# A change to a kernel

A Trainium2 kernel in raw Bass. Each change is traced through the code before it is run; then its result is given, and at the end why.

## The inputs

From the reference program:

~~~python
D_MODEL = 1024
BATCH = 1
SEQ = 256
DEPTH = 1
DEC_BATCH = 8
DEC_SEQ = 16
PAST_LEN = 128
CHUNK = 64
ATT_HEADS = 16
ATT_HEAD_DIM = 64
ATT_KV_HEADS = 4
ATT_WIDTH = ATT_HEADS * ATT_HEAD_DIM
KV_WIDTH = ATT_KV_HEADS * ATT_HEAD_DIM
IDX_HEADS = 4
IDX_DIM = 64
TOPK_MAX = 256
Q_BLOCK = 128
ROPE_THETA = 500000.0
ROPE_FRACTION = 4
SSM_D_INNER = 2 * D_MODEL
SSM_HEAD_DIM = 64
SSM_HEADS = SSM_D_INNER // SSM_HEAD_DIM
SSM_GROUPS = 4
SSM_D_STATE = 128
CONV_WIDTH = 4
CONV_DIM = SSM_D_INNER + 2 * SSM_GROUPS * SSM_D_STATE
N_BRANCHES = 2
IN_SPLITS = (ATT_WIDTH, KV_WIDTH, KV_WIDTH, IDX_HEADS * IDX_DIM, IDX_DIM, IDX_HEADS,
             SSM_D_INNER, CONV_DIM, SSM_HEADS, N_BRANCHES * D_MODEL)
IN_DIM = sum(IN_SPLITS)
PEER_HEADS = 8
PEER_NKEYS = 128
PEER_EXPERTS = PEER_NKEYS * PEER_NKEYS
PEER_QDIM = 256
PEER_TOPK = 16
PEER_BLOCK = 256
DN_ALPHA = (2.0 * DEPTH) ** 0.25
DN_BETA = (8.0 * DEPTH) ** -0.25
LN_EPS = 1e-5
RMS_EPS = 1e-5
NEG_INF = -1e30
~~~

The reference program's inputs, by name, type and shape:

~~~text
x_prompt: float32 [1, 256, 1024]
x_sample: float32 [8, 16, 1024]
cache_k: float32 [1, 8, 128, 4, 64]
cache_v: float32 [1, 8, 128, 4, 64]
cache_kidx: float32 [1, 8, 128, 64]
state_conv: float32 [1, 8, 3, 3072]
state_ssm: float32 [1, 8, 32, 64, 128]
w_in: float32 [1, 1024, 9060]
b_gate: float32 [1, 2048]
conv_w: float32 [1, 4, 3072]
conv_b: float32 [1, 3072]
dt_bias: float32 [1, 32]
a_log: float32 [1, 32]
d_skip: float32 [1, 32]
ssm_norm_w: float32 [1, 2048]
w_attn_br: float32 [1, 1024, 1024]
w_ssm_br: float32 [1, 2048, 1024]
w_out: float32 [1, 1024, 1024]
ln1_g: float32 [1, 1024]
ln1_b: float32 [1, 1024]
peer_wq: float32 [1, 1024, 2048]
peer_keys1: float32 [1, 128, 128]
peer_keys2: float32 [1, 128, 128]
peer_u: float32 [1, 16384, 1024]
peer_v: float32 [1, 16384, 1024]
ln2_g: float32 [1, 1024]
ln2_b: float32 [1, 1024]
~~~

## The kernel

This version passes the check below. Parts that the changes do not touch are left out, as marked.

~~~python
from contextlib import ExitStack, contextmanager
import numpy as np
import concourse.bass as bass
from concourse import mybir
from concourse.alu_op_type import AluOpType as ALU
ACT = mybir.ActivationFunctionType
F32 = mybir.dt.float32
U32 = mybir.dt.uint32
AX_X = mybir.AxisListType.X
ds = bass.ds
P = 128
D = 1024
KC = D // P
TILES = 3
TOK = TILES * P
SEQ, DEC_B, DEC_S, PAST = 256, 8, 16, 128
HEADS, HD, KVH, REP = 16, 64, 4, 4
IH = 4
CHUNK = 64
TOPK_P, TOPK_S = 64, 36
DI, SH, G, N = 2048, 32, 4, 128
CONV, CW = 3072, 4
CC = CONV // P
PH, NK, PTOP = 8, 128, 16
ALPHA = 2.0 ** 0.25
EPS = 1e-5
NEG = -1e30
GONE = -3e38
LOG_SCALE = HD ** -0.5
O_K, O_V, O_QI, O_KI, O_WI = 1024, 1280, 1536, 1792, 1856
O_Z = 1860
O_XBC = O_Z + DI
O_DT = O_XBC + CONV
O_GATE = O_DT + SH
SEG = DEC_S + CW - 1
ROWS = DEC_B * (CW - 1) + CW + 1
VR, SR = 4, 2
WB = 2
RING = 3
SLOTS = RING * WB
BLOCKS = PH * PTOP // WB
TOTAL = TILES * BLOCKS
TICKS = TOTAL + 2
PARTS = 4
PART = BLOCKS // PARTS
DIAGS = 4
EARLY, CONVS, HALF = 2, CC // 4, KC // 2
LATE = 8
STATES, SOON = 8, 6
FILLS = 8
FILL_AT = dict(dt=(2,), keys=(1,), item1=(1,), item2=(1, 0))
TICKS_AT = dict(dt=(0,), z=(1, 0), gates=(1, 0), xbt=(2,), y=(2, 1), late=(2, 1), last=(2,))
LN2_AT = {2 * BLOCKS + 12: 0, 2 * BLOCKS + 24: 1}
TILE = (2, 0, 1)
# ... lines 55 to 96 left out
    def __init__(self, tick, limit, places):
        self.tick, self.limit, self.places, self.n, self.seen = tick, limit, places, 0, []
    def run(self, times):
        for _ in range(times):
            if self.n < self.limit:
                self.tick(self.n)
                self.n += 1
    def at(self, place):
        share = self.places(place)
        self.run(share[self.seen.count(place) % len(share)])
        self.seen.append(place)
def tick_places(place):
    return TICKS_AT.get(place, (1,))
def fill_places(place):
    return FILL_AT.get(place, (0,))
class Count:
    def __init__(self, sem, start=0, step=1):
        self.sem, self.n, self.step = sem, start, step
    def give(self, ins):
        ins.then_inc(self.sem, self.step)
        self.n += 1
        return ins
    def take(self, eng):
        self.n += 1
        eng.wait_ge(self.sem, self.n * self.step)
    def upto(self, eng):
        eng.wait_ge(self.sem, self.n * self.step)
class Own:
    def __init__(self, eng, sem):
        self.eng, self.step = eng, Count(sem)
        self.last = self.step
    def __call__(self, ins, signal=None):
        self.last = self.step if signal is None else signal
        return self.last.give(ins)
    def settle(self):
        self.last.upto(self.eng)
class Pass:
    def __init__(self, n):
        self.n, self.t, self.streams, self.first = n, TILE[n], TILE[n] == 2, n == 0
        self.nrow = DEC_B * (CW - 1) if self.streams else CW - 1
        self.raw = DEC_B * SEG if self.streams else CW - 1 + P
        self.keys = 2 * P if self.t else P
def build(nc, a, out, where):
    ctx = ExitStack()
    with ctx:
        def sb(name, words, dt=F32):
            return ctx.enter_context(nc.sbuf_tensor(name, [P, words], dt))
        def sem(name):
            return ctx.enter_context(nc.semaphore(name))
        cst = sb("cst", a["table"].shape[1])
        def const(name):
            at, shape = where[name]
            v = cst[:, at:at + int(np.prod(shape))]
            if len(shape) == 2:
                v = v.rearrange("p (a b) -> p a b", a=shape[0])
            return v
# ... lines 153 to 163 left out
        LAY, CARRY, PEER = 18688, 3656, 2 * SLOTS * D
        KEPT = TILES * D + 2 * TILES * P + 256 + P + DIAGS * WB * 64 + 512
        BIG = sb("BIG", LAY + CARRY + PEER + KEPT)
        big = [0]
        def take(words):
            v = BIG[:, big[0]:big[0] + words]
            big[0] += words
            return v
        xT = take(KC * P).rearrange("p (k t) -> p k t", k=KC)
        C, YD, B, Z, GX, W = take(CC * P), take(3584), take(2048), take(2048), take(2048), take(4864)
# ... lines 174 to 180 left out
        H = [take(D) for _ in range(TILES)]
# ... lines 182 to 185 left out
        diag = take(DIAGS * WB * 64).rearrange("p (j n) -> p j n", j=DIAGS * WB)
        bgrow = take(512)
        xc = C.rearrange("p (c t) -> p c t", c=CC)
        yTv = C[:, 0:2048].rearrange("p (k t) -> p k t", k=16)
        sc, cand = C[:, 0:2048], C[:, 2048:3072]
        ya, attnT, xbt = YD[:, 0:D], YD[:, D:2 * D].rearrange("p (k t) -> p k t", k=KC), YD[:, D:D + 2560]
        tails, qp = YD[:, 0:3072], YD[:, 0:2048]
        qkv = y = B
        x2, ln2 = B[:, D:2 * D], B.rearrange("p (a n) -> p a n", a=2)
        qT = Z.rearrange("p (c t) -> p c t", c=16)
# ... lines 196 to 201 left out
        def lay(q):
# ... lines 203 to 217 left out
            if q.streams:
                big[0] = zone + 4672
                q.kc = take(2048).rearrange("p (b n) -> p b n", b=DEC_B)
                q.kic = take(512).rearrange("p (b n) -> p b n", b=DEC_B)
                q.vc = take(2048).rearrange("p (b n) -> p b n", b=DEC_B)
            spot = big[0]
            q.lm = [take(1024).rearrange("p (r s) -> p r s", r=REP) for _ in range(2)]
            q.PT = take(1024).rearrange("p (h r t) -> p h r t", h=2, r=REP)
            if q.streams:
                q.qm = take(512).rearrange("p (r t) -> p r t", r=REP)
                q.tail = take(CC * q.nrow).rearrange("p (c j) -> p c j", c=CC)
                far = [take(D) for _ in range(2)]
                q.keys2 = take(256).rearrange("p (a n) -> p a n", a=2)
                assert big[0] <= LAY + CARRY + PEER
                big[0] = spot
# ... lines 233 to 242 left out
            if q.streams:
                q.CTm = [take(256).rearrange("p (a t) -> p a t", a=2) for _ in range(2)]
                q.Bm = [take(256).rearrange("p (a n) -> p a n", a=2) for _ in range(2)]
                q.pT = take(4096).rearrange("p (b n) -> p b n", b=DEC_B)
                q.sst = [v.rearrange("p (b n) -> p b n", b=DEC_B)
                         for v in [W[:, k * D:(k + 1) * D] for k in range(4)] + far + [take(D), take(D)]]
                assert big[0] <= zone + 13440
            else:
                assert big[0] <= LAY
        passes = [Pass(n) for n in range(TILES)]
        for q in passes:
            lay(q)
        room = [None]
        def tiny(words, dt=F32):
            r = room[0]
            v = r[0][:, r[1]:r[1] + words]
            r[1] += words
            assert r[1] <= r[0].shape[1], r[1]
            return v if dt is F32 else v.bitcast(dt)
# ... lines 262 to 279 left out
        psum = [ctx.enter_context(nc.psum_tensor(f"bank{i}", [P, 512], F32)) for i in range(8)]
        acc = psum[6:8]
        const_in, rows_in, par_in, wdt_in, bg_in = (sem(s) for s in ("const_in", "rows_in", "par_in", "wdt_in", "bg_in"))
        w_in_sem = [sem(f"wbuf{i}_loaded") for i in range(4)]
        vb_filled, vb_drained = sem("v_bank_filled"), sem("v_bank_drained")
        sb_filled, sb_drained = sem("s_bank_filled"), sem("s_bank_drained")
        dve_step = sem("dve_step")
        fill_done, fill_kept = sem("sample_fill_done"), sem("sample_fill_kept")
        conv_done, silu_done, tails_ready = sem("conv_done"), sem("silu_done"), sem("tails_ready")
        rope_done, cache_in = sem("rope_done"), sem("cache_in")
        x_in, tails_out, kv_out, x2_in, ln1_in = ([sem(f"{s}{n}") for n in range(TILES)]
                                                  for s in ("x_in", "tails_out", "kv_out", "x2_in", "ln1_in"))
        max_ready, exp_done, probs_ready = sem("max_ready"), sem("exp_done"), sem("probs_ready")
        dt_e, dt_v = sem("dt_steps_by_act"), sem("dt_steps_by_dve")
        a_ready, sum_ready, ex_ready = sem("a_ready"), sem("sums_ready"), sem("decays_ready")
        gates_ready = sem("gates_ready")
        seg_ready, seg_exp, mt_ready = sem("seg_ready"), sem("seg_exp"), sem("mt_ready")
        old_in = [sem(f"old_state{k}_in") for k in range(STATES)]
        new_ready, new_out = sem("new_state_ready"), [sem(f"new_state{k}_out") for k in range(STATES)]
        pso_out = sem("prompt_state_out")
        y_done = sem("tile_y_done")
# ... lines 301 to 303 left out
        var1_ready, root1_ready, h_ready = sem("var1_ready"), sem("root1_ready"), sem("h_ready")
        keys_in, score_e, score_v = sem("keys_in"), sem("ts_shifted"), sem("ts_exp")
        idx_ready = sem("idx_ready")
        u_in = [sem(f"u_in{j}") for j in range(SLOTS)]
# ... lines 308 to 310 left out
        var2_ready, root2_ready, y_out_ready, y_out = (sem(s) for s in ("var2_ready", "root2_ready", "y_out_ready", "y_out"))
        before, nv, ns = {}, 0, 0
        for q in passes:
            n, s, t = q.n, q.streams, q.t
            ssd_v = 1 + G * 4 + G * (t > 0) + G * (t < 2) + 64 * s
            ssd_s = 5 + (33 if s else 4 * (t == 1))
            for name, v, w in [("x", 0, 2), ("conv", 0, CONVS), ("rows", 3 * q.first, 0), ("dt", 0, 1), ("qkv", 0, 4),
                               ("z", 0, 8 * (not q.first)), ("tails", 0, 6 * (t != 0)),
                               ("attention", 3 + KVH * 3, 2 + 5 * s + 3 * KVH), ("ya", 2, 0), ("ssd", ssd_v, ssd_s),
                               ("yT", 0, 4), ("ym", 2, 0), ("mixedT", 0, 2), ("out", 2, 0), ("hT", 0, 2), ("keysT", 0, int(q.first)),
                               ("wq", 2, 10), ("end", 0, 0)]:
                before[n, name] = (nv, ns)
                nv, ns = nv + v, ns + w
        items = [KVH] + list(range(KVH))
        block = ctx.enter_context(nc.Block())
        places = []
        @block.sync
        def _(sp):
            def load_x(q, dst, done):
                src = a["x_sample"].rearrange("b s n -> (b s) n") if q.streams else a["x_prompt"][0][q.t * P:(q.t + 1) * P]
                sp.dma_start(dst, src).then_inc(done, 16)
            def wtile(w, at, n=512):
                return w[:, at:at + n].rearrange("(k p) n -> p k n", p=P)
            w_in = a["w_in"][0]
            free = [None] * 4
            count, halves = [0], [0]
            def load(source, released):
                for h in range(2):
                    b = count[0] % 4
                    count[0] += 1
                    if free[b] is not None:
                        sp.wait_ge(*free[b])
                    sp.dma_start(wbuf[b], source[:, HALF * h:HALF * h + HALF, :]).then_inc(w_in_sem[b], 16)
                    if h == 1 and released is not None:
                        free[b] = released
                    else:
                        halves[0] += 1
                        free[b] = (half_used, halves[0])
            def load_wide(w, at, released):
                source = wtile(w, at, 2 * 512)
                for h in range(4):
                    b = count[0] % 4
                    count[0] += 1
                    if free[b] is not None:
                        sp.wait_ge(*free[b])
                    sp.dma_start(wide[b], source[:, 2 * h:2 * h + 2, :]).then_inc(w_in_sem[b], 16)
                    if h == 3 and released is not None:
                        free[b] = released
                    else:
                        halves[0] += 1
                        free[b] = (half_used, halves[0])
            old = a["state_ssm"][0].rearrange("b (c h) q n -> c (h q) b n", h=2)
            new = out["s_ssm"][0].rearrange("b (c h) q n -> c (h q) b n", h=2)
            def old_state(c):
                sp.dma_start(passes[0].sst[c % STATES], old[c]).then_inc(old_in[c % STATES], 16)
            def store_new_rows(q):
                t = q.t
                if t != 0:
                    sp.wait_ge(sb_drained, SR + before[q.n, "attention"][1])
                    dst = out["s_conv"][0].rearrange("b j n -> (b j) n") if t == 2 else out["p_conv"][0, 0]
                    sp.dma_start(dst, tails[0:q.nrow, :]).then_inc(tails_out[q.n], 16)
                sp.wait_ge(rope_done, q.n + 1)
                for name, o, n in (("k", O_K, 256), ("v", O_V, 256), ("kidx", O_KI, 64)):
                    if t < 2:
                        dst = out["p_" + name][0, 0, t * P:(t + 1) * P]
                        dst = dst.rearrange("s v n -> s (v n)") if n == 256 else dst
                    else:
                        dst = out["s_" + name][0]
                        dst = dst.rearrange("b s v n -> (b s) (v n)") if n == 256 else dst.rearrange("b s n -> (b s) n")
                    sp.dma_start(dst, qkv[:, o:o + n]).then_inc(kv_out[q.n], 16)
            sp.dma_start(ident, a["table"][:, 0:P]).then_inc(const_in, 16)
            load_x(passes[0], x1, x_in[0])
            for q in passes:
                n = q.n
                at = {name: before[n, name] for name in ("conv", "qkv", "z", "ya", "ym", "out", "wq")}
                for i in range(CONVS // 2):
                    load_wide(w_in, O_XBC + 1024 * i, (sb_filled, at["conv"][1] + 2 * i + 2))
                    if q.first and i == 0:
                        sp.dma_start(rowsin[0:24, :], a["state_conv"][0].rearrange("b j n -> (b j) n")).then_inc(rows_in, 16)
                        sp.dma_start(rowsin[24:28, :], a["conv_w"][0]).then_inc(rows_in, 16)
                        sp.dma_start(rowsin[28:29, :], a["conv_b"]).then_inc(rows_in, 16)
                        sp.dma_start(normin[0:16, :], a["ssm_norm_w"][0].rearrange("(c p) -> c p", p=P)).then_inc(rows_in, 16)
                    if q.first and i == 2:
                        sp.dma_start(cst[:, P:], a["table"][:, P:]).then_inc(const_in, 16)
                for j in range(2):
                    load_wide(w_in, 1024 * j, (sb_filled, at["qkv"][1] + 2 * j + 2))
                if q.first:
                    sp.dma_start(q.kc, a["cache_k"][0].rearrange("b s v n -> s b (v n)")).then_inc(cache_in, 16)
                    sp.dma_start(q.kic, a["cache_kidx"][0].rearrange("b s n -> s b n")).then_inc(cache_in, 16)
                    sp.dma_start(q.vc, a["cache_v"][0].rearrange("b s v n -> s b (v n)")).then_inc(cache_in, 16)
                    sp.dma_start(bgrow[0:4, :], a["b_gate"][0].rearrange("(r n) -> r n", n=512)).then_inc(bg_in, 16)
                    sp.dma_start(q.keys2[:, 0, :], a["peer_keys1"][0]).then_inc(keys_in, 16)
                    sp.dma_start(q.keys2[:, 1, :], a["peer_keys2"][0]).then_inc(keys_in, 16)
                for j in range(8 if q.first else 0):
                    if j == 2:
                        for c in range(SOON):
                            old_state(c)
                        store_new_rows(q)
                    load(wtile(w_in, O_Z + 512 * j if j < 4 else O_GATE + 512 * (j - 4)), (fill_done, j + 1))
                for j in range(0 if q.first else 4):
                    load_wide(w_in, O_Z + 1024 * j if j < 2 else O_GATE + 1024 * (j - 2), (sb_filled, at["z"][1] + 2 * j + 2))
                load_wide(a["w_attn_br"][0], 0, (vb_filled, at["ya"][0] + 2))
                if not q.first:
                    store_new_rows(q)
                for b in range(2):
                    load_wide(a["w_ssm_br"][0][D * b:D * (b + 1)], 0, (vb_filled, at["ym"][0] + 2) if b else None)
                    if b:
                        continue
                    if q.first:
                        sp.wait_ge(vb_filled, before[n, "ssd"][0])
                        for c in range(SOON, STATES):
                            old_state(c)
                        for c in range(16):
                            sp.wait_ge(new_ready, 2 * (c + 1))
                            sp.dma_start(new[c], q.sst[c % STATES]).then_inc(new_out[c % STATES], 16)
                            if 1 <= c and c - 1 + STATES < 16:
                                k = (c - 1) % STATES
                                sp.wait_ge(new_out[k], 16 * ((c - 1) // STATES + 1))
                                old_state(c - 1 + STATES)
                        for k in range(STATES):
                            sp.wait_ge(new_out[k], 16 * (16 // STATES))
                    if q.t == 1:
                        sp.wait_ge(sb_drained, SR + before[n, "yT"][1])
                        sp.dma_start(out["p_ssm"][0, 0].rearrange("(c h) q n -> (h q) c n", h=2),
                                     pso.rearrange("p (c n) -> p c n", c=16)).then_inc(pso_out, 16)
                    sp.wait_ge(y_done, n + 1)
                    for k, name in enumerate(("ln1_g", "ln1_b")):
                        sp.dma_start(ln1[:, k, :], a[name][0].partition_broadcast(P)).then_inc(ln1_in[n], 16)
                    sp.wait_ge(sb_filled, before[n, "ym"][1])
                    load_x(q, x2, x2_in[n])
                load_wide(a["w_out"][0], 0, (vb_filled, at["out"][0] + 2))
                if n + 1 < TILES:
                    sp.wait_ge(mixed_ready, 2 * (n + 1))
                    load_x(passes[n + 1], x1, x_in[n + 1])
                for j in range(4):
                    load(wtile(a["peer_wq"][0], 512 * j), (sb_filled, at["wq"][1] + (1, 3, 5, 6)[j]))
            sp.wait_ge(h_ready, TILES)
            for i, name in enumerate(("ln2_g", "ln2_b")):
                sp.dma_start(ln2[:, i, :], a[name][0].partition_broadcast(P)).then_inc(ln2_in, 16)
            for n, t in enumerate(TILE):
                dst = out["y_sample"].rearrange("b s n -> (b s) n") if t == 2 else out["y_prompt"][0][t * P:(t + 1) * P]
                sp.wait_ge(y_out_ready, n + 1)
                sp.dma_start(dst, yout[n]).then_inc(y_out, 16)
            sp.wait_ge(pso_out, 16)
            for q in passes:
                sp.wait_ge(kv_out[q.n], 16 * 3)
                if q.t:
                    sp.wait_ge(tails_out[q.n], 16)
            sp.wait_ge(y_out, 16 * TILES)
        @block.gpsimd
        def _(pool):
            for i, name in enumerate(("dt_bias", "a_log", "d_skip")):
                pool.dma_start(headp[:, i * SH:(i + 1) * SH], a[name][0].partition_broadcast(P)).then_inc(par_in, 16)
            pool.dma_start(wdt, a["w_in"][0][:, O_DT:O_DT + SH].rearrange("(k p) n -> p k n", p=P)).then_inc(wdt_in, 16)
            table_u, table_v = a["peer_u"][0], a["peer_v"][0]
            def gather(table, slot, col, done):
                pool.indirect_dma_start(slot, None, table, bass.IndirectOffsetOnAxis(ap=eidx[:, col:col + 1], axis=0)).then_inc(done, 16)
            for b in range(TICKS):
                if b < TOTAL:
                    if b % PART == 0:
                        pool.wait_ge(idx_ready, b // PART + 1)
                    for j in range(WB):
                        if b >= RING:
                            pool.wait_ge(dot_done, WB * (b - RING) + j + 1)
                        k = b % RING * WB + j
                        gather(table_u, uslot[k], WB * b + j, u_in[k])
                c = b - 1
                if 0 <= c < TOTAL:
                    for j in range(WB):
                        if c >= RING:
                            pool.wait_ge(v_used, WB * (c - RING) + j + 1)
                        k = c % RING * WB + j
                        gather(table_v, vslot[k], WB * c + j, v_in[k])
        @block.tensor
        def _(pe):
            vf, vd = Count(vb_filled), Count(vb_drained)
            sf, sd = Count(sb_filled), Count(sb_drained)
            loaded = [Count(s, step=16) for s in w_in_sem]
            tile_at = [0]
            mm = nc.tensor.matmul
            def expert_rows(b, j):
                k = b % RING * WB + j
                pe.wait_ge(v_in[k], 16 * (b // RING + 1))
                dg = diag[:, b % DIAGS * WB + j, :]
                for i in range(2):
                    rows = slice(64 * i, 64 * i + 64)
                    for half in range(2):
                        last = mm(acc[i][64 * half:64 * half + 64, :], dg[rows, :],
                                  vslot[k][rows, 512 * half:512 * half + 512], start=False, stop=False, skip_group_check=True)
                last.then_inc(v_used, 1)
            def open_sums():
                for i in range(2):
                    mm(acc[i][:, :], zero, cst[:, 0:512], start=True, stop=False, skip_group_check=True)
            def close_sums():
                for i in range(2):
                    end = mm(acc[i][:, :], zero, cst[:, 0:512], start=False, stop=True, skip_group_check=True)
                end.then_inc(acc_full, 1)
# ... lines 508 to 523 left out
            def weights(view=wbuf):
                b = tile_at[0] % 4
                tile_at[0] += 1
                loaded[b].take(pe)
                return view[b]
            def row_tile(dst, lhs, first=True, end=True):
                for h in range(2):
                    w = weights()
                    for k in range(HALF):
                        last = mm(dst[:, :], lhs[:, HALF * h + k, :], w[:, k, :], start=(first and h + k == 0),
                                  stop=(end and h == 1 and k == HALF - 1))
                    if h == 0 or not end:
                        last.then_inc(half_used, 1)
                return last
            def gate_bias(dst, j):
                mm(dst[:, :], ident[0:4, j:j + 1].to_broadcast([4, P]), bgrow[0:4, :], start=True, stop=False)
            def in_tile(dst, j):
                if j >= 4:
                    gate_bias(dst, j - 4)
                return row_tile(dst, xT, j < 4)
            def wide_tile(lhs, ring, bank, middle, bias=None, dsts=None, end=True):
                first = dsts is None
                dsts = [] if first else dsts
                for h in range(4):
                    w = weights(wide)
                    for c in range(2):
# ... lines 550 to 553 left out
                        for k in range(2):
                            last = mm(dsts[c][:, :], lhs[:, 2 * h + k, :], w[:, k, 512 * c:512 * c + 512],
                                      start=(first and bias is None and h + k == 0), stop=(end and h == 3 and k == 1))
                        if end and h == 3:
                            last.then_inc(ring.sem, 1)
                    if h < 3 or not end:
                        last.then_inc(half_used, 1)
                    if h == 1 and middle is not None:
                        middle()
                if end:
                    ring.n += 2
                return dsts
            def fill(k):
                if k >= FILLS:
                    return
                if k >= 2:
                    pe.wait_ge(fill_kept, k - 1)
                if k == 4:
                    pe.wait_ge(bg_in, 16)
                in_tile(psum[6 + k % 2], k).then_inc(fill_done, 1)
            fills = Steps(fill, FILLS + 1, fill_places)
            def vbank(ahead=0):
                vd.take(pe)
                return psum[(vf.n + ahead) % VR]
            def sbank(ahead=0):
                sd.take(pe)
                return psum[VR + (sf.n + ahead) % SR]
            def v_written():
                pe.wait_ge(vb_drained, VR + vf.n)
            def s_written():
                pe.wait_ge(sb_drained, SR + sf.n)
            def turn(dst, src, ids):
                return nc.tensor.transpose(dst, src, ids)
            def rows_to_T(src, quarter):
                dst = sbank()
                for i in range(4):
                    last = turn(dst[:, i * P:(i + 1) * P], src[:, (4 * quarter + i) * P:(4 * quarter + i + 1) * P], ident)
                sf.give(last)
            def x_to_T(q):
                pe.wait_ge(x_in[q.n], 16)
                if q.first:
                    pe.wait_ge(const_in, 16)
                for half in range(2):
                    rows_to_T(x1, half)
            def conv_wide(i, middle):
# ... lines 599 to 601 left out
                for h in range(4):
                    w = weights(wide)
                    for c in range(2):
                        if len(dsts) <= c:
                            dsts.append(sbank(c))
                        for k in range(2):
                            for j in range(4):
                                last = mm(dsts[c][:, j * P:(j + 1) * P], w[:, k, (4 * c + j) * P:(4 * c + j + 1) * P],
                                          xT[:, 2 * h + k, :], start=(h + k + j == 0), stop=(h == 3 and k == 1),
                                          skip_group_check=True)
                        if h == 3:
                            last.then_inc(sb_filled, 1)
                    if h < 3:
                        last.then_inc(half_used, 1)
# ... lines 616 to 618 left out
            def mixer(q):
                t = q.t
                step = fills.at if q.first else steps.at
                def phase(name):
                    assert (vf.n, sf.n) == before[q.n, name], (name, vf.n, sf.n, before[q.n, name])
                def product(lhs, ring, bank):
                    ring.give(row_tile(bank(), lhs))
# ... lines 626 to 647 left out
                sf.give(last)
                phase("qkv")
                for _ in range(2):
                    wide_tile(xT, sf, sbank, lambda: step("qkv"))
                    step("qkv")
                phase("z")
                if not q.first:
# ... lines 655 to 658 left out
                step("dt")
                phase("tails")
                if t != 0:
                    if q.streams:
                        pe.wait_ge(tails_ready, 1)
                    for c in range(6):
                        dst = sbank()
                        for i in range(4):
                            src = q.tail[:, 4 * c + i, :] if q.streams else q.xraw[:, 4 * c + i, P:P + 3]
                            last = turn(dst[0:q.nrow, i * P:(i + 1) * P], src, ident)
                        sf.give(last)
                step("tails")
                phase("attention")
                pe.wait_ge(rope_done, q.n + 1)
                dst = sbank()
                for v in range(KVH):
# ... lines 675 to 678 left out
                if q.streams:
                    pe.wait_ge(cache_in, 16 * 3)
                    for v in range(5):
                        dst = sbank()
# ... lines 683 to 689 left out
                def turn_q(o):
                    dst = vbank()
                    for r in range(REP):
                        for half in range(2 if q.streams else 1):
                            last = mm(dst[64 * half:64 * half + 64, r * P:(r + 1) * P],
                                      qkv[:, o + r * HD:o + (r + 1) * HD], ident, start=True, stop=True)
                    vf.give(last)
# ... lines 697 to 709 left out
                def turn_probs(v):
                    n = q.n * KVH + v
                    pe.wait_ge(probs_ready, n + 1)
                    lm = q.lm[n % 2]
                    for half in range(2):
                        dst = sbank()
                        for r in range(REP):
                            if half == 0 or t > 0:
                                last = turn(dst[:, r * P:(r + 1) * P], lm[:, r, half * P:(half + 1) * P], ident)
                            elif r == 0:
                                last = turn(dst[:, 0:P], lm[:, 0, 0:P], ident)
                        sf.give(last)
# ... lines 722 to 783 left out
                def decays(g):
                    dst = vbank()
                    vf.give(mm(dst[:, 0:P], xc[:, 16 + g, :], xc[:, 20 + g, :], start=True, stop=True))
                    for half in range(2):
                        dst = vbank()
                        for i in range(4):
                            hh = g * 8 + half * 4 + i
                            last = mm(dst[:, i * P:(i + 1) * P], av[:, hh:hh + 1].to_broadcast([P, P]),
                                      tri[:, t // 2, :], start=True, stop=True)
                        vf.give(last)
                decays(0)
                for g in range(G):
# ... lines 796 to 800 left out
                    if t == 2:
                        for c in range(4 * g, 4 * g + 4):
                            pe.wait_ge(old_in[c % STATES], 16 * (c // STATES + 1))
                            for half in range(2):
                                dst = sbank()
# ... lines 806 to 865 left out
                if q.first:
                    pe.wait_ge(keys_in, 32)
                    dst = sbank()
                    for i in range(2):
# ... lines 870 to 872 left out
                def scores(quarters, ring, bank):
                    s_written()
                    for quarter in quarters:
                        rows_to_T(qp, quarter)
                    s_written()
                    for quarter in quarters:
                        dst = bank()
                        for i in range(4):
                            last = mm(dst[:, i * P:(i + 1) * P], qT[:, 4 * quarter + i, :], keysT[:, i % 2, :],
                                      start=True, stop=True)
                        ring.give(last)
# ... lines 884 to 912 left out
        def _(act):
            sf, sd = Count(sb_filled), Count(sb_drained, start=SR)
            act.sem_inc(sb_drained, SR)
            def bank():
                k = sf.n % SR
                sf.take(act)
                return psum[VR + k]
            def f(o, i, func=ACT.Copy, **kw):
                return nc.scalar.activation(o, i, func, **kw)
            def root(n, which, ready, done):
                mv, rs = norms[which][1:]
                act.wait_ge(ready, n + 1)
                f(rs[:, 0:1], mv[:, 1:2], ACT.Sqrt, bias=eps).then_inc(done, 1)
# ... lines 926 to 939 left out
            def kept(j):
                return (Z if j < 4 else GX)[:, j % 4 * 512:j % 4 * 512 + 512]
            def fill(k):
                k -= 1
                if 0 <= k < FILLS:
                    act.wait_ge(fill_done, k + 1)
                    f(kept(k), psum[6 + k % 2][:, :]).then_inc(fill_kept, 1)
            fills = Steps(fill, FILLS + 1, fill_places)
            def exp_scores(n, part):
                act.wait_ge(score_e, PARTS * n + part + 1)
                v = ts16[:, 2 * part:2 * part + 2, :]
                f(v, v, ACT.Exp).then_inc(score_v, 1)
            def keep_T(half):
                src = bank()
                sd.give(f(xT[:, 4 * half:4 * half + 4, :], src[:, :].rearrange("p (k s) -> p k s", k=4)))
            def conv_tile(q, i):
                src, c = bank(), slice(4 * i, 4 * i + 4)
                if q.streams:
                    for k in range(4):
                        last = f(q.xraw[:, 4 * i + k, :].rearrange("p (b s) -> p b s", b=DEC_B)[:, :, 3:SEG],
                                 src[:, k * P:(k + 1) * P].rearrange("p (b s) -> p b s", b=DEC_B))
                    sd.give(last)
                else:
                    sd.give(f(q.xraw[:, c, 3:3 + P], src[:, :].rearrange("p (c t) -> p c t", c=4)))
            def mixer(q):
# ... lines 965 to 988 left out
                def time_steps():
                    act.wait_ge(dt_v, 2 * q.n + 1)
                    if q.first:
                        f(negA, headp[:, SH:2 * SH], ACT.Exp)
                    f(dtu, dta, ACT.Exp, scale=-1.0).then_inc(dt_e, 1)
                    act.wait_ge(dt_v, 2 * q.n + 2)
                    f(dtw, dtw, ACT.Ln).then_inc(dt_e, 1)
                    act.wait_ge(conv_done, CC * (q.n + 1))
                    f(C, C, ACT.Silu).then_inc(silu_done, 1)
                def glu():
                    f(Z, Z, ACT.Silu)
                    f(GX, GX, ACT.Sigmoid).then_inc(gates_ready, 1)
# ... lines 1001 to 1028 left out
                def exps(v):
                    n = q.n * KVH + v
                    act.wait_ge(max_ready, n + 1)
                    for r in range(REP):
                        o = 4 * (n % 2) + r
                        row = q.lm[n % 2][:, r, 0:q.keys]
                        last = f(row, row, ACT.Exp, scale=LOG_SCALE, bias=nmx[:, o:o + 1], accum_out=sums[:, o:o + 1])
                    last.then_inc(exp_done, 1)
                def keep_probs():
                    for half in range(2):
                        src = bank()
                        if half == 0 or t > 0:
                            sd.give(f(q.PT[:, half, :, :], src[:, :].rearrange("p (r s) -> p r s", r=REP)))
                        else:
                            sd.give(f(q.PT[:, 1, 0, :], src[:, 0:P]))
                def keep_heads(v):
                    if v == 0 and t != 0:
                        act.wait_ge(tails_out[q.n], 16)
                    src = bank()
                    sd.give(f(attnT[:, 2 * v:2 * v + 2, :], src[:, 0:256].rearrange("p (r s) -> p r s", r=2)))
# ... lines 1049 to 1070 left out
                f(ex[:, 2 * SH:3 * SH], ex[:, 2 * SH:3 * SH], ACT.Exp).then_inc(ex_ready, 1)
                act.wait_ge(vb_filled, before[q.n, "ssd"][0])
                for c in range(5):
                    src = bank()
# ... lines 1075 to 1117 left out
                def keep_qT(quarters):
                    for quarter in quarters:
                        src = bank()
                        sd.give(f(qT[:, 4 * quarter:4 * quarter + 4, :], src[:, :].rearrange("p (c s) -> p c s", c=4)))
                def keep_qp(j):
                    src = bank()
                    sd.give(f(qp[:, j * 512:(j + 1) * 512], src[:, :]))
# ... lines 1125 to 1161 left out
        def _(dve):
# ... lines 1163 to 1167 left out
            def bank():
                k = vf.n % VR
                vf.take(dve)
                return psum[k]
            def bc(ap, shape):
                return ap.to_broadcast([P] + list(shape))
# ... lines 1174 to 1189 left out
            def add_experts(n):
                dve.wait_ge(acc_full, n + 1)
                for half in range(2):
                    c = slice(half * 512, (half + 1) * 512)
                    for i in range(2):
                        rows = slice(64 * i, 64 * i + 64)
                        own(stt(H[n][rows, c], H[n][rows, c], ALPHA, acc[i][64 * half:64 * half + 64, :], ALU.mult, ALU.add))
                own.settle()
                dve.sem_inc(acc_read, 1)
            def last_norm(n):
                dve.wait_ge(ln2_in, 32)
                layer_norm(H[n], yout[n], n, 1, ln2[:, 0, :], ln2[:, 1, :], var2_ready, root2_ready, y_out_ready)
# ... lines 1202 to 1218 left out
            def fir(row, res, wr):
                own(tsc(res, row[0], wr[:, 24:25], wr[:, 28:29], ALU.mult, ALU.add))
                own.settle()
                for k in range(1, CW - 1):
                    own(stt(res, row[k], wr[:, 24 + k:25 + k], res, ALU.mult, ALU.add))
                    own.settle()
                return stt(res, row[3], wr[:, 27:28], res, ALU.mult, ALU.add)
            def mixer(q):
# ... lines 1227 to 1237 left out
                else:
                    dve.wait_ge(sb_drained, SR + before[q.n - 1, "end"][1])
                    pick(q.n - 1, 2, lambda: step("conv"))
                    pick(q.n - 1, 3, lambda: step("qkv"))
# ... lines 1242 to 1264 left out
                if q.first:
                    dve.wait_ge(const_in, 32)
                dve.wait_ge(sb_drained, SR + before[q.n, "z"][1])
                def rope(o, heads):
                    v = qkv[:, o:o + heads * HD].rearrange("p (h n) -> p h n", h=heads)
                    T = [x[:, 0:heads * 8].rearrange("p (h n) -> p h n", h=heads) for x in q.rtmp]
                    c, s = bc(cos[:, t, :].unsqueeze(1), [heads, 8]), bc(sin[:, t, :].unsqueeze(1), [heads, 8])
                    own(tt(T[0], v[:, :, 0:8], c, ALU.mult))
                    own(tt(T[1], v[:, :, 8:16], s, ALU.mult))
                    own(tt(T[2], v[:, :, 8:16], c, ALU.mult))
                    own(tt(T[3], v[:, :, 0:8], s, ALU.mult))
                    own.settle()
                    own(tt(v[:, :, 0:8], T[0], T[1], ALU.subtract))
                    own(tt(v[:, :, 8:16], T[2], T[3], ALU.add))
                    own.settle()
# ... lines 1280 to 1322 left out
                def keep_q():
                    src = bank()
                    v = src[:, :].rearrange("p (r s) -> p r s", r=REP)
                    if t < 2:
                        vd.give(cp(q.qn[0:64, :, :], v[0:64]))
                    else:
                        cp(q.qn[0:64, :, :], v[0:64])
                        vd.give(tt(q.qm, v, bc(pair.unsqueeze(1), [REP, P]), ALU.mult))
                S = q.keys
# ... lines 1332 to 1366 left out
                def logits(v):
                    n = q.n * KVH + v
                    if v >= 2:
                        dve.wait_ge(sb_filled, first_s + 3 * (v - 2) + 2)
                    lm = q.lm[n % 2]
                    for pr in range(2):
# ... lines 1373 to 1380 left out
                def normalise(v):
                    n = q.n * KVH + v
                    o = 4 * (n % 2)
                    dve.wait_ge(exp_done, n + 1)
                    own(nc.vector.reciprocal(rec[:, o:o + 4], sums[:, o:o + 4]))
                    own.settle()
                    lm = q.lm[n % 2]
                    tt(lm[:, :, 0:S], lm[:, :, 0:S], bc(rec[:, o:o + 4].unsqueeze(2), [REP, S]), ALU.mult).then_inc(probs_ready, 1)
                if q.streams:
                    dve.wait_ge(cache_in, 16 * 3)
                keep_q()
                for m, v in enumerate(items):
# ... lines 1393 to 1415 left out
                dve.wait_ge(ex_ready, q.n + 1)
                dve.wait_ge(kv_out[q.n], 16 * 3)
                dve.wait_ge(sb_drained, SR + before[q.n, "ssd"][1] + 5 + (t == 2))
                step("xbt")
                xs = xbt[:, 0:DI].rearrange("p (h n) -> p h n", h=SH)
# ... lines 1421 to 1528 left out
            def best_of_two(rows):
                for at in (slice(0, 8), slice(8, 16)):
                    for s, val, idx in rows:
                        own(nc.vector.max(val[:, at], s))
                    own.settle()
                    for s, val, idx in rows:
                        own(nc.vector.max_index(idx[:, at], val[:, at], s))
                    own.settle()
                    if at.start == 0:
                        for s, val, idx in rows:
                            own(nc.vector.match_replace(s, val[:, at], s, GONE))
                        own.settle()
# ... lines 1541 to 1592 left out
            steps.limit = TICKS
            dve.wait_ge(sb_drained, SR + before[2, "end"][1])
            for part in (2, 3):
                pick(2, part, lambda: steps.at("last"))
# ... lines 1597 to 1601 left out
_INS = ['x_prompt', 'x_sample', 'cache_k', 'cache_v', 'cache_kidx', 'state_conv', 'state_ssm', 'w_in', 'b_gate', 'conv_w',
        'conv_b', 'dt_bias', 'a_log', 'd_skip', 'ssm_norm_w', 'w_attn_br', 'w_ssm_br', 'w_out', 'ln1_g', 'ln1_b',
        'peer_wq', 'peer_keys1', 'peer_keys2', 'peer_u', 'peer_v', 'ln2_g', 'ln2_b']
_OUTS = [("y_prompt", (1, SEQ, D)), ("y_sample", (DEC_B, DEC_S, D)), ("p_k", (1, 1, SEQ, KVH, HD)), ("p_v", (1, 1, SEQ, KVH, HD)),
# ... lines 1606 to 1608 left out
def kernel(**inputs):
# ... lines 1610 to 1615 left out
    for name in _INS + ["table"]:
        v = np.ascontiguousarray(table if name == "table" else inputs[name])
        arrays[f"in_{name}_dram"] = v
        a[name] = nc.dram_tensor(f"in_{name}_dram", v.shape, _mybir.dt.from_np(v.dtype), kind="ExternalInput").ap()
    for name, shape in _OUTS:
        out[name] = nc.dram_tensor(f"out_{name}_dram", shape, F32, kind="ExternalOutput").ap()
# ... lines 1622 to 1625 left out
~~~

## The check

Each version is built for the chip and then run in the instruction-level simulator with its race detector on. The run must end, and the outputs must be finite and agree with the reference within bounds. A version can fail by a data race, a semaphore race, a deadlock, NaN or inf, wrong values, a read of memory that it has not written, or a refusal by the build. The simulator fills memory that was never written with NaN and refuses most reads of bytes that still belong to an earlier tile.

## Change 1, to the kernel above

~~~diff
--- before.py
+++ after.py
@@ -359,24 +359,15 @@
                     else:
                         halves[0] += 1
                         free[b] = (half_used, halves[0])
-            old = a["state_ssm"][0].rearrange("b (c h) q n -> c (h q) b n", h=2)
-            new = out["s_ssm"][0].rearrange("b (c h) q n -> c (h q) b n", h=2)
-            def old_state(c):
-                sp.dma_start(passes[0].sst[c % STATES], old[c]).then_inc(old_in[c % STATES], 16)
             def store_new_rows(q):
                 t = q.t
                 if t != 0:
                     sp.wait_ge(sb_drained, SR + before[q.n, "attention"][1])
-                    dst = out["s_conv"][0].rearrange("b j n -> (b j) n") if t == 2 else out["p_conv"][0, 0]
-                    sp.dma_start(dst, tails[0:q.nrow, :]).then_inc(tails_out[q.n], 16)
+                    sp.dma_start(out["p_conv"][0, 0], tails[0:q.nrow, :]).then_inc(tails_out[q.n], 16)
                 sp.wait_ge(rope_done, q.n + 1)
                 for name, o, n in (("k", O_K, 256), ("v", O_V, 256), ("kidx", O_KI, 64)):
-                    if t < 2:
-                        dst = out["p_" + name][0, 0, t * P:(t + 1) * P]
-                        dst = dst.rearrange("s v n -> s (v n)") if n == 256 else dst
-                    else:
-                        dst = out["s_" + name][0]
-                        dst = dst.rearrange("b s v n -> (b s) (v n)") if n == 256 else dst.rearrange("b s n -> (b s) n")
+                    dst = out["p_" + name][0, 0, t * P:(t + 1) * P]
+                    dst = dst.rearrange("s v n -> s (v n)") if n == 256 else dst
                     sp.dma_start(dst, qkv[:, o:o + n]).then_inc(kv_out[q.n], 16)
             sp.dma_start(ident, a["table"][:, 0:P]).then_inc(const_in, 16)
             load_x(passes[0], x1, x_in[0])
@@ -394,18 +385,7 @@
                         sp.dma_start(cst[:, P:], a["table"][:, P:]).then_inc(const_in, 16)
                 for j in range(2):
                     load_wide(w_in, 1024 * j, (sb_filled, at["qkv"][1] + 2 * j + 2))
-                if q.first:
-                    sp.dma_start(q.kc, a["cache_k"][0].rearrange("b s v n -> s b (v n)")).then_inc(cache_in, 16)
-                    sp.dma_start(q.kic, a["cache_kidx"][0].rearrange("b s n -> s b n")).then_inc(cache_in, 16)
-                    sp.dma_start(q.vc, a["cache_v"][0].rearrange("b s v n -> s b (v n)")).then_inc(cache_in, 16)
-                    sp.dma_start(bgrow[0:4, :], a["b_gate"][0].rearrange("(r n) -> r n", n=512)).then_inc(bg_in, 16)
-                    sp.dma_start(q.keys2[:, 0, :], a["peer_keys1"][0]).then_inc(keys_in, 16)
-                    sp.dma_start(q.keys2[:, 1, :], a["peer_keys2"][0]).then_inc(keys_in, 16)
                 for j in range(8 if q.first else 0):
-                    if j == 2:
-                        for c in range(SOON):
-                            old_state(c)
-                        store_new_rows(q)
                     load(wtile(w_in, O_Z + 512 * j if j < 4 else O_GATE + 512 * (j - 4)), (fill_done, j + 1))
                 for j in range(0 if q.first else 4):
                     load_wide(w_in, O_Z + 1024 * j if j < 2 else O_GATE + 1024 * (j - 2), (sb_filled, at["z"][1] + 2 * j + 2))
@@ -416,24 +396,13 @@
                     load_wide(a["w_ssm_br"][0][D * b:D * (b + 1)], 0, (vb_filled, at["ym"][0] + 2) if b else None)
                     if b:
                         continue
-                    if q.first:
-                        sp.wait_ge(vb_filled, before[n, "ssd"][0])
-                        for c in range(SOON, STATES):
-                            old_state(c)
-                        for c in range(16):
-                            sp.wait_ge(new_ready, 2 * (c + 1))
-                            sp.dma_start(new[c], q.sst[c % STATES]).then_inc(new_out[c % STATES], 16)
-                            if 1 <= c and c - 1 + STATES < 16:
-                                k = (c - 1) % STATES
-                                sp.wait_ge(new_out[k], 16 * ((c - 1) // STATES + 1))
-                                old_state(c - 1 + STATES)
-                        for k in range(STATES):
-                            sp.wait_ge(new_out[k], 16 * (16 // STATES))
                     if q.t == 1:
                         sp.wait_ge(sb_drained, SR + before[n, "yT"][1])
                         sp.dma_start(out["p_ssm"][0, 0].rearrange("(c h) q n -> (h q) c n", h=2),
                                      pso.rearrange("p (c n) -> p c n", c=16)).then_inc(pso_out, 16)
                     sp.wait_ge(y_done, n + 1)
+                    for k in range(STATES if q.first else 0):
+                        sp.wait_ge(new_out[k], 16 * (16 // STATES))
                     for k, name in enumerate(("ln1_g", "ln1_b")):
                         sp.dma_start(ln1[:, k, :], a[name][0].partition_broadcast(P)).then_inc(ln1_in[n], 16)
                     sp.wait_ge(sb_filled, before[n, "ym"][1])
@@ -462,6 +431,43 @@
             for i, name in enumerate(("dt_bias", "a_log", "d_skip")):
                 pool.dma_start(headp[:, i * SH:(i + 1) * SH], a[name][0].partition_broadcast(P)).then_inc(par_in, 16)
             pool.dma_start(wdt, a["w_in"][0][:, O_DT:O_DT + SH].rearrange("(k p) n -> p k n", p=P)).then_inc(wdt_in, 16)
+            q = passes[0]
+            old = a["state_ssm"][0].rearrange("b (c h) q n -> c (h q) b n", h=2)
+            new = out["s_ssm"][0].rearrange("b (c h) q n -> c (h q) b n", h=2)
+            def old_state(c):
+                pool.dma_start(q.sst[c % STATES], old[c]).then_inc(old_in[c % STATES], 16)
+            def sample_rows():
+                pool.wait_ge(sb_filled, before[0, "qkv"][1])
+                pool.dma_start(q.kc, a["cache_k"][0].rearrange("b s v n -> s b (v n)")).then_inc(cache_in, 16)
+                pool.dma_start(q.kic, a["cache_kidx"][0].rearrange("b s n -> s b n")).then_inc(cache_in, 16)
+                pool.dma_start(q.vc, a["cache_v"][0].rearrange("b s v n -> s b (v n)")).then_inc(cache_in, 16)
+                pool.dma_start(bgrow[0:4, :], a["b_gate"][0].rearrange("(r n) -> r n", n=512)).then_inc(bg_in, 16)
+                pool.dma_start(q.keys2[:, 0, :], a["peer_keys1"][0]).then_inc(keys_in, 16)
+                pool.dma_start(q.keys2[:, 1, :], a["peer_keys2"][0]).then_inc(keys_in, 16)
+                pool.wait_ge(sb_drained, SR + before[0, "attention"][1])
+                pool.dma_start(out["s_conv"][0].rearrange("b j n -> (b j) n"), tails[0:q.nrow, :]).then_inc(tails_out[0], 16)
+                pool.wait_ge(rope_done, 1)
+                for name, o, n in (("k", O_K, 256), ("v", O_V, 256), ("kidx", O_KI, 64)):
+                    dst = out["s_" + name][0]
+                    dst = dst.rearrange("b s v n -> (b s) (v n)") if n == 256 else dst.rearrange("b s n -> (b s) n")
+                    pool.dma_start(dst, qkv[:, o:o + n]).then_inc(kv_out[0], 16)
+            def sample_states():
+                for c in range(SOON):
+                    old_state(c)
+                pool.wait_ge(vb_filled, before[0, "ssd"][0])
+                for c in range(SOON, STATES):
+                    old_state(c)
+                for c in range(16):
+                    pool.wait_ge(new_ready, 2 * (c + 1))
+                    pool.dma_start(new[c], q.sst[c % STATES]).then_inc(new_out[c % STATES], 16)
+                    if 1 <= c and c - 1 + STATES < 16:
+                        k = (c - 1) % STATES
+                        pool.wait_ge(new_out[k], 16 * ((c - 1) // STATES + 1))
+                        old_state(c - 1 + STATES)
+                for k in range(STATES):
+                    pool.wait_ge(new_out[k], 16 * (16 // STATES))
+            sample_rows()
+            sample_states()
             table_u, table_v = a["peer_u"][0], a["peer_v"][0]
             def gather(table, slot, col, done):
                 pool.indirect_dma_start(slot, None, table, bass.IndirectOffsetOnAxis(ap=eidx[:, col:col + 1], axis=0)).then_inc(done, 16)
~~~

### Trace

1. Hunks in order.
   - Hunk 1 (SP): `old`, `new` and `old_state` are removed. `store_new_rows` loses its `t == 2` targets `s_conv`, `s_k`, `s_v` and `s_kidx`.
   - Hunk 2 (SP): removes the loads of `q.kc`, `q.kic`, `q.vc`, `bgrow` and `q.keys2` (`cache_in`, `bg_in`, `keys_in`), and the `j == 2` block with `old_state(0..5)` and `store_new_rows(q)`.
   - Hunk 3 (SP): removes the state loop and adds waits on `new_out[k]` >= 32 after `y_done`.
   - Hunk 4 (Pool): adds `sample_rows()` and `sample_states()` ahead of all gathers, on `sst`, `tails`, `qkv` and the same semaphores.

2. Counts of `before` for pass 0 (`streams`, t = 2).
   - `ns` runs x 0, conv 2, rows 8, dt 8, qkv 9, z 13. The z term adds 0 because `q.first` holds. Tails is 13 and attention 19.
   - So the Pool waits `sb_filled >= 9`, then `sb_drained >= 2 + 19 = 21`, then `rope_done >= 1`.
   - Each count is reached by PE or ACT. The printed increments of `sb_filled` are all on PE instructions, and those of `sb_drained` are ACT's. MATMULs complete in program order and ACT is strict FIFO, so no threshold is met by a foreign increment.

3. Hunk 1: is any sample store lost or sent to the wrong place?
   - The remaining SP call is under `if not q.first`, so passes 1 and 2 have t = 0 and t = 1. `p_conv` with `q.nrow` = 3 is right for t = 1, and t = 0 skips it.
   - `s_conv` gets `tails[0:24]` and 8·3 = 24 rows. K and V go out as 128 rows of 256 words, and kidx as 128 rows of 64.
   - Each store is issued once. `kv_out[0]` reaches 48 and `tails_out[0]` reaches 16, which the final SP waits ask for.

4. Hunk 2, cache loads: is `sb_filled >= 9` too early for what lay under `q.kc`?
   - On SP, the second qkv `load_wide` first passed `free[3] = (sb_filled, 11)`, so the loads used to come after 11. Now they come after 9, two conv-projection banks sooner.
   - The areas `xT` to `W` take 1024 + 3072 + 3584 + 2048·3 + 4864 = 18688 words, equal to `LAY`. `q.kc` starts at `zone + 4672`. The definition of `zone` is left out.
   - By 9, PE has completed the x turns, the conv matmuls, the rows and dt. Its reads of staged rows and `wdt` are therefore over.
   - Between 9 and 11, PE only reads `xT` and weight buffers for the first wide qkv tile. ACT drains the last conv tile and dt, the conv one into `q.xraw`.

5. Could `q.xraw` share bytes with `q.kc`?
   - `fir` reads the convolution rows on DVE, and its progress was not tied to `sb_filled >= 11` in the printed lines.
   - The passing order would already overwrite a shared row before its FIR read, so the two are live together and must be disjoint. The same holds for `q.tail`, which is taken from another range after `spot`.
   - The exact places in `lay` are left out. No printed reader sits in the 9-to-11 gap, which leaves a small residue of doubt.

6. `bgrow` and `keys2`.
   - `bgrow` has its own 512 words in the kept area. PE waits `bg_in` 16 at `fill(4)`.
   - Fills begin at place `dt` (share 2), called after `phase("z")`, so PE has already posted 13 on `sb_filled`. The Pool's 9 cannot wait on a fill.
   - `keys2` has 256 words after `far`. PE waits `keys_in` 32 before reading it.

7. Do `old_state(0..5)` start early enough, and after the former users?
   - Formerly SP had loaded fill tiles 0 and 1. Buffer 3 of tile 1 required `sb_filled >= 13`.
   - Now the Pool has passed `sb_drained >= 21`, which implies 19 fills, since ACT waits `sb_filled` for each bank. That guard is stronger.
   - Loading later is safe for readers, since PE waits `old_in[c % STATES]` at 16·(c // 8 + 1).
   - `sst[6]` and `sst[7]` still wait `vb_filled >= before[0, "ssd"][0]`.

8. State loop by hand.
   - c = 0 waits `new_ready` 2 and stores from slot 0. c = 1 stores slot 1, waits `new_out[0] >= 16` and loads state 8 into slot 0.
   - c = 8 waits `new_ready` 18 and stores slot 0 a second time, then waits `new_out[7] >= 16` and loads 15 into slot 7.
   - c = 9 gives 16, which is not below 16, so nothing is loaded. c = 15 stores slot 7, and the closing waits are 32 each.
   - The second store on any `new_out[k]` follows a completed wait at 16 on the same semaphore. Two DMAs therefore never mix their partial increments, a danger the Trainium skill describes in its DMA page.
   - Likewise the second load on `old_in[k]` follows new state c, which depends on PE having consumed the first load.

9. Shared counters: `cache_in` has three DMAs and is waited at 48, `keys_in` two at 32, `kv_out[0]` three at 48. Every printed wait takes the full total, so no partial count is mistaken for a completion.

10. Stores against overwriters.
    - `tails` overlays `attnT`. ACT's `keep_heads` waits `tails_out[q.n]` at v == 0 when t != 0, and t = 2 qualifies.
    - `qkv` is the bytes of `y` and `x2`. DVE waits `kv_out[q.n]` 48 before the ssd writes, and SP's `x2` load follows `y_done`. The Pool's reads are ordered by the same edges as SP's were.
    - The Pool's own read of `qkv` is after `rope_done` from DVE, and the V columns are covered by `sb_drained >= 21`.

11. Hunk 3: SP now reaches `y_done` and then waits `new_out[k] >= 32`, still before the `ln1` DMAs and hence before the second `w_ssm_br` half, `x2` and the next `x1`. Everything downstream of SP still sees the states stored. Both waiters ask a final value of 32, and nothing clears the semaphore.

12. SP runs ahead.
    - It no longer stalls at j == 2. Fill loads 2 to 7, `w_attn_br` and the first half of `w_ssm_br` go on at once.
    - Each passes `free[b]`, from `half_used`, `fill_done` or `vb_filled`, before refilling a buffer. The removed waits protected `tails`, `qkv` and `sst`, not weight buffers.

13. Is there a cycle?
    - The Pool needs PE, ACT and DVE up to attention, then ssd, then `new_ready` 32. Through the ssd phase pass 0's PE uses `fills.at`, not `steps.at`, and gathers start only after `idx_ready`, made after this pass's queries.
    - The ssd steps need `old_in`, supplied by this same Pool sequence in the needed order. ACT's wait on `tails_out[0]` needs drained 21, all given before it.
    - `tick` and `pick` are left out, but nothing printed in pass 0 needs a gather before the states finish. No cycle forms.

14. Gathers over the slots: the sample data may share bytes with `uslot` and `vslot`. The Pool itself has waited `new_out` 32 on all eight. Reads of `keys2` and the caches precede `idx_ready` in the pass's chain.

15. Legality on the Pool queue.
    - All transfers are fp32 to fp32 between SBUF and DRAM, with no transpose. The Trainium skill allows plain copies on the software path but warns about too many descriptors for the Pool carveout.
    - `kc` and one state each have 128·8 = 1024 runs. The existing `wdt` load on the same queue also has 128·8 = 1024 runs.
    - Sixteen states in and out are spaced by waits. The back-to-back burst is larger than before, which the Trainium skill gives no number for.
    - Names `before`, `passes`, `tails`, `qkv` and `bgrow` are in `build`'s scope, and SP keeps no use of `old_state`.

16. Weighing: the riskiest new access is the cache load at `sb_filled >= 9` instead of 11. It is covered by PE having finished x, conv, rows and dt, and by the disjointness argued in step 5; `lay` is unseen. The state traffic closes on `new_out[k]` 32, waited on both queues. The forecast is that the version passes, with a race under `q.kc` as the leading alternative.

Verdict before the run: it passes the check (chance of passing: 88 in 100).

### Result

The version passed the check. It also gave the right result on a Trainium2 chip.

## Why change 1 passed

A near version failed with a data race:

~~~text
RaceCondition: Single-core race (core 0)
WRITE(BIG) without proper synchronization with prior op READ(BIG) that updates new_state2_out to 32, but this WRITE only waited on new_state2_out >= 16. Both are SDMA packets (numbered per (queue, engine) ring, over the whole run, in the order their producers registered them): prior is packets on SWDGE queue 0 (qPoolDynamic) engines 0,1,2,3,4,5,6,7,8,9,10,11,12,13,14,15 (#40 on engine 0); current is packets on HWDGE queue of SP (qSPDynamicHW) engines 0,1,2,3,4,5,6,7,8,9,10,11,12,13,14,15 (#51 on engine 0): different DMA queues, and nothing but a waited semaphore orders packets across queues. R [cut]
[cut]
~~~

From that version to this one:

~~~diff
--- before.py
+++ after.py
@@ -402,4 +402,6 @@
                                      pso.rearrange("p (c n) -> p c n", c=16)).then_inc(pso_out, 16)
                     sp.wait_ge(y_done, n + 1)
+                    for k in range(STATES if q.first else 0):
+                        sp.wait_ge(new_out[k], 16 * (16 // STATES))
                     for k, name in enumerate(("ln1_g", "ln1_b")):
                         sp.dma_start(ln1[:, k, :], a[name][0].partition_broadcast(P)).then_inc(ln1_in[n], 16)
~~~

The easiest place to break is SP's first load into `BIG` after pass 0's `y_done`. The state stores now run on the Pool queue, and `y_done` does not say whether the second store of each slot has landed.

Slot 2 is `W[:, 2 * D:3 * D]`. It stores state 2 and then state 10 with `pool.dma_start(new[c], q.sst[c % STATES])`. State 10 enters the slot only after the Pool waited `new_out[2]` at 16, so that wait reaches SP through the compute chain. Only the wait for the second store, at 32, is missing from that chain.

The message says this: the prior READ brings `new_state2_out` to 32, while SP's WRITE had waited on 16 only. The Pool's own closing waits do not hold SP.

The added `sp.wait_ge(new_out[k], 16 * (16 // STATES))` gives SP 32 on all eight semaphores before the `ln1` loads. The WRITE is likely one of those; the message does not name the destination, and the place of `ln1` is not printed.

In the original kernel SP ran the store loop itself and ended it with the same eight waits. The deciding rule, that only a waited semaphore orders packets across queues, is in the message. The DMA page agrees: nothing orders DMAs across the engines, and the data has landed only at the full increment.

The trace in hindsight. The forecast was right. Step 11 decided it: SP waits for 32 before the `ln1` DMAs. It did not say that states in `W` are still being read, or that `y_done` alone leaves only 16 known.

Step 4, "two conv-projection banks sooner", is false: 9 is 2 x, 6 conv and 1 dt, so the two banks up to 11 are the first wide qkv tile. Step 15, "Sixteen states in and out are spaced by waits", is false: `for c in range(SOON)` issues six loads with none between. Step 2, "Each count is reached by PE or ACT", does not hold for `rope_done`: step 10 itself gives it to DVE, where `rope` runs.

Step 16 ranked the cache load first; the near run points to the stores against SP's later write. Steps 4, 5, 12 and 14 leaned on the left-out layout. The pass settles the `q.kc` doubt for the checker, and the chip run gave the right result.

To carry over. When DMAs that read a buffer move to another engine's queue, check that the engine which later overwrites the buffer waits for the last store's full count itself, or for a signal of an engine that has waited for it; a compute signal such as `y_done` may carry only the count of an earlier store.
